# A change to a kernel

A Trainium2 kernel in Tile. Each change is traced through the code before it is run; then its result is given, and at the end why.

## The inputs

From the reference program:

~~~python
D_MODEL = 1024
BATCH = 1
SEQ = 256
DEPTH = 2
EPS = 1e-6
GLA_HEADS = 4
GLA_DK = 128
GLA_DV = 256
GLA_GATE_RANK = 16
GLA_GATE_TAU = 16.0
GLA_CHUNK = 64
GLA_PROJ = GLA_HEADS * (2 * GLA_DK + 2 * GLA_DV) + GLA_GATE_RANK
SWA_HEADS = 16
SWA_KV_HEADS = 4
SWA_GROUP = SWA_HEADS // SWA_KV_HEADS
SWA_HEAD_DIM = 64
SWA_WINDOW = 128
SWA_BLOCK = 128
ROT_DIM = SWA_HEAD_DIM // 4
ROPE_THETA = 500000.0
PEER_HEADS = 8
PEER_N_KEYS = 128
PEER_EXPERTS = PEER_N_KEYS * PEER_N_KEYS
PEER_TOPK = 16
PEER_QDIM = 256
PEER_BLOCK = 128
CHUNK = 64
Q_BLOCK = 128
D_FF = 4 * D_MODEL
A_HEADS = 4
A_DQK = 128
A_DV = D_MODEL // A_HEADS
B_HEADS = 8
B_NOPE = 128
B_ROPE = 64
B_VDIM = D_MODEL // B_HEADS
B_QLORA = 384
B_KVLORA = 256
ROPE_THETA_2 = 10000.0
N_A = DEPTH // 2
N_B = DEPTH - N_A
A_PROJ = A_HEADS * (2 * A_DQK + A_DV) + D_MODEL + 2 * A_HEADS
_drawn_inputs = setup_inputs
def setup_inputs(seed=0):
    out = dict(first_inputs(seed))
    for name, value in second_inputs(seed + 1).items():
        if name != "x":
            out[name + "_2"] = value
    return out
def setup_inputs(seed=0):
    import zlib
    import numpy as np
    out = dict(_drawn_inputs(seed))
    spreads = {}
    factors = {'norm_g': 3.314,
     'gla_b_g2': 4.359,
     'gla_norm_g': 7.062,
     'kv_mod_b': 6.407,
     'kv_norm_g': 8.0,
     'swa_sinks': 8.0,
     'mod_b_2': 2.682,
     'norm_g_2': 3.094,
     'a_head_norm_2': 8.0,
     'b_q_norm_2': 8.0,
     'kv_mod_b_2': 8.0,
     'kv_norm_2': 8.0,
     'kv_lora_norm_2': 8.0}
    for name, (base, spread) in spreads.items():
        noise = np.random.default_rng([zlib.crc32(name.encode()), seed]).standard_normal(out[name].shape)
        drawn = base * np.exp(spread * noise) if base else spread * noise
        out[name] = __import__('jax').numpy.asarray(drawn.astype(out[name].dtype))
    for name, factor in factors.items():
        out[name] = (out[name] * factor).astype(out[name].dtype)
    return out
~~~

## The kernel

This version passes the check below. Parts that the changes do not touch are left out, as marked.

~~~python
from collections import deque
from contextlib import ExitStack
import numpy as np
import concourse.bass as bass
import concourse.tile as tile
from concourse import act_sets, mybir
from concourse._compat import with_exitstack
F32 = mybir.dt.float32
F32R = mybir.dt.float32r
I32 = mybir.dt.int32
U32 = mybir.dt.uint32
AF = mybir.ActivationFunctionType
ALU = mybir.AluOpType
X = mybir.AxisListType.X
PSUM = bass.MemoryType.PSUM
TABLES = {n: i for i, n in enumerate(act_sets.set_names())}
T = 256
D = 1024
KD = D // 128
# ... lines 20 to 41 left out
):
    _cst(_n, _k)
def _constants():
    p = np.arange(128)
    f = np.arange(128)
    out = {}
    out["ident"] = np.eye(128)
    out["iota"] = np.tile(f, (128, 1))
    def rot(head, half):
        r = np.zeros((128, 128))
        for h in range(0, 128, head):
            for d in range(half):
                r[h + d, h + d + half] = -1.0
                r[h + d + half, h + d] = 1.0
        return r.T
    out["rot1"] = rot(64, 8)
    out["rot2"] = rot(64, 32)
    out["cmask"] = (p[:, None] <= f[None, :]) & (p[:, None] // 64 == f[None, :] // 64)
    swa = np.full((128, 384), NEG)
    swa[:, :128][p[:, None] >= f[None, :]] = 0.0
    m = np.arange(256)
    rel = p[:, None] + 128 - m[None, :]
    swa[:, 128:][(rel >= 0) & (rel < 128)] = 0.0
    out["swa"] = swa
    mla = np.full((128, 384), NEG)
    mla[:, :128][p[:, None] // 64 >= f[None, :] // 64] = 0.0
    mla[:, 128:][(128 + p[:, None]) // 64 >= m[None, :] // 64] = 0.0
    out["mla"] = mla
    sel = np.zeros((128, 4, 128))
    for h in range(4):
        sel[32 * h, h, :] = 1.0
    out["sel"] = sel.reshape(128, 512)
    return np.concatenate([out[n] for n in CONST if n != "_n"], 1).astype(np.float32)
def _inv_freqs():
    f = np.float32
    i1 = f(500000.0) ** (-np.arange(0, 16, 2, dtype=f) / f(16))
    i2 = f(10000.0) ** (-np.arange(0, 64, 2, dtype=f) / f(64))
    c1 = np.zeros(128, f)
    c2 = np.zeros(128, f)
    for h in range(0, 128, 64):
        c1[h:h + 8] = i1
        c1[h + 8:h + 16] = i1
        c2[h:h + 32] = i2
        c2[h + 32:h + 64] = i2
    return c1, c2
def _om(w):
    k, n = w.shape
    w = w.reshape(k // 128, 128, n // 128, 128)
    return [w[:, :, j].transpose(1, 0, 2).reshape(128, k) for j in range(n // 128)]
def _kom(w):
    k, n = w.shape
    b = w.reshape(k // 128, 128, n // 128, 128).transpose(1, 0, 2, 3).reshape(128, -1)
    return [b[:, i:i + 1024] for i in range(0, b.shape[1], 1024)]
def _km(w):
    return [w[k:k + 128] for k in range(0, w.shape[0], 128)]
def _pad(w, n):
    return np.concatenate([w, np.zeros((w.shape[0], n - w.shape[1]), w.dtype)], 1)
def _weight_chunks(a):
    c = []
    def zipped(*lists):
        return [x for group in zip(*lists) for x in group]
    w = a["gla_w_in"][0]
    c += zipped(_km(w[:, 2048:3072]), _km(w[:, 1024:2048]))
    c += _om(_pad(w[:, 3072:3088], 128))
    c += zipped(_om(w[:, 512:1024]), _om(w[:, :512]))
    c += _km(a["gla_w_out"][0])
    def peer(l):
        q = a["peer_w_q"][l]
        r = _kom(q[:, :384]) + _kom(q[:, 384:896]) + _om(q[:, 896:])
        u = a["peer_u"][l].reshape(128, 128, 8, 128)
        v = a["peer_v"][l].reshape(128, 128, 1024)
        r += [u[:, j].transpose(2, 1, 0).reshape(128, 1024) for j in range(128)]
        r += [v[:, j] for j in range(128)]
        return r
    c += peer(0)
    kv = a["kv_w"]
    c += _kom(kv)
    heads = []
    for j in range(8):
        lo = 8 * (j // 4) + j % 4
# ... lines 122 to 128 stand in the diff
        w1 = a["ffn_w1_2"][l]
        r = _kom(w1[:, :128 * GROUP])
        w1 = _om(w1)
        w2 = _km(a["ffn_w2_2"][l])
        r += w1[GROUP:LEAD]
        for j in range(32):
            r += w1[j + LEAD:j + LEAD + 1] + [w2[j]]
        return r
    w = a["a_w_in_2"][0]
    kq = [x for h in range(0, 512, 128) for x in (w[:, 512 + h:640 + h], w[:, h:h + 128])]
    c += _kom(np.concatenate([np.repeat(w[:, 3072:3080], 32, axis=1)] + kq[:2], 1))
    c += _km(w[:, 1024:2048])
    c += [x for m in kq[2:] for x in _om(m)]
    og = w[:, 2048:3072].reshape(4, 2, 128, 2, 512).transpose(3, 0, 2, 1, 4)
    c += [og[e, i].reshape(128, 1024) for e in range(2) for i in range(4)]
    c += _km(a["a_w_out_2"][0])
    c += ffn(0)
    wd = a["w_dkv_2"]
    c += _kom(np.concatenate([wd, wd[:, 256:320]], 1))
    c += _kom(a["b_w_qa_2"][0])
    wu = a["w_ukv_2"].reshape(256, 8, 256)
    kn = _om(wu[:, :, :128].reshape(256, 1024))
    c += [np.concatenate(kn[4 * i:4 * i + 4], 1) for i in range(2)]
    c += _km(wu[:, :, 128:].reshape(256, 1024))
    wb = a["b_w_qb_2"][0].reshape(384, 8, 192)
    for j in range(4):
        rope = np.concatenate([wb[:, 2 * j, 128:], wb[:, 2 * j + 1, 128:]], 1)
        c.append(np.concatenate(_om(rope) + _om(wb[:, 2 * j, :128]), 1))
        c += _om(wb[:, 2 * j + 1, :128])
    c += _km(a["b_w_o_2"][0])
    c += ffn(1)
    return c
def _widths():
    full = 1024
    w = [full] * (1 + 4 + 4 + 8 + 8 + 8)
    w += [full] * (16 + 128 + 128)
    w += [full] * (2 + 2 + 8 + 8)
    w += [full] * (16 + 128 + 128)
    w += [full] * (2 + 4 + 4 + 8 + 8 + 8 + 64)
    w += [full] * (3 + 3 + 2 + 2)
    w += [768, 384] * 4
    w += [full] * (8 + 64)
    return w
WIDTHS = _widths()
MOD_ORDER = []
def _mods(base, parts):
    for q in parts:
        MOD_ORDER.extend(range(base + 8 * q, base + 8 * q + 8))
for _k in range(8):
    MOD_ORDER.extend((8 + _k, _k))
_mods(0, (2, 4, 3, 5))
_mods(96, (1, 0))
_mods(48, (1, 0, 2, 4, 3, 5))
_mods(112, (1, 0, 2, 4, 3, 5))
_mods(208, (1, 0))
_mods(160, (1, 0, 2, 4, 3, 5))
def _mod_tiles(a):
    def rows(w):
        return w.T.reshape(-1, 128, D)
    every = [rows(a["mod_w"][0]), rows(a["mod_w"][1]), rows(a["kv_mod_w"]),
             rows(a["mod_w_2"][0]), rows(a["mod_w_2"][1]), rows(a["kv_mod_w_2"])]
    out = np.empty((224, 128, D), np.float32)
    starts = (0, 48, 96, 112, 160, 208)
    where = {n: i for i, n in enumerate(MOD_ORDER)}
    for s, r in zip(starts, every):
        for i in range(r.shape[0]):
            out[where[s + i]] = r[i]
    return out
def _columns(a):
    def col(v):
        return np.asarray(v).reshape(-1, 128).T
    i1, i2 = _inv_freqs()
    g = a["a_b_gates_2"][0]
    parts = {
        "modb": np.concatenate([col(a["mod_b"]), col(a["kv_mod_b"]), col(a["mod_b_2"]),
                                col(a["kv_mod_b_2"])], 1),
        "norm_g": col(a["norm_g"]), "kv_norm_g": col(a["kv_norm_g"]),
        "final_g": col(a["final_norm_g"]), "norm_g2": col(a["norm_g_2"]),
        "kv_norm2": col(a["kv_norm_2"]), "b_g2": col(a["gla_b_g2"]),
        "b_q_norm": col(a["b_q_norm_2"]), "kv_lora": col(a["kv_lora_norm_2"]),
# ... lines 209 to 214 left out
class Stream:
    RAW, HI, LO = 3, 3, 3
    def __init__(self, k, dram):
        self.k, self.nc, self.dram = k, k.nc, dram
        self.off = [0]
        for w in WIDTHS:
            self.off.append(self.off[-1] + 128 * w)
# ... lines 222 to 250 left out
    def next(self, budget=1400, prepare=True):
        i = self.at
        if prepare:
            self.prepare()
            self.k.pump(budget)
        self.at += 1
        return self.hi.pop(i), self.lo.pop(i)
class Region:
    def __init__(self, ap):
        self.ap, self.at, self.tags = ap, 0, {}
    def tile(self, shape, dtype, name=None, tag=None, bufs=1):
        n = int(np.prod(shape[1:]))
        key = tag or name
        if key not in self.tags:
            self.tags[key] = ([self.cut(n) for _ in range(bufs)], [0])
        tiles, at = self.tags[key]
        at[0] += 1
        t = tiles[at[0] % bufs]
        return t if dtype == F32 else t.bitcast(dtype)
# ... lines 270 to 273 left out
class Stats:
    def __init__(self, k, pool, dim, n, dst=None, tag=""):
        self.k, self.pool, self.dim, self.n, self.dst, self.tag = k, pool, dim, n, dst, tag
        self.seen, self.squares, self.ready, self.first = 0, deque(), deque(), True
        self.ss = k.pw([128, T])
    def add(self, src, scale=1.0):
        q = self.pool.tile([128, T], F32, name="sq", tag="sq" + self.tag, bufs=6)
        self.k.nc.scalar.activation(q, src, AF.Square, scale=scale)
        self.squares.append((self.seen, q))
        self.seen += 1
    def pairs(self, lag=0):
        while self.squares and self.squares[0][0] + lag < self.seen:
# ... lines 286 to 294 left out
            self.ready.append((i, q))
# ... lines 296 to 314 left out
class Fold:
    def __init__(self, k, pool, a, b, squares=None, name="xa", second=None, prep=()):
        self.k, self.a, self.second, self.prep = k, a, second, prep
# ... lines 318 to 321 left out
        if second is not None:
            self.stats.append(Stats(k, squares, D, KD, tag="2"))
# ... lines 324 to 329 left out
    def tile(self, d):
        nc, k = self.k.nc, self.k
        hi, lo = (t[:, d, :T] for t in self.x)
        a = self.a[:, d:d + 1]
        nc.scalar.activation(hi, k.x[:, d], AF.Copy, scale=a)
        for i, st in enumerate(self.stats):
            st.add(k.x[:, d], self.second[:, d:d + 1] if i else 1.0)
        self.end()
        self.late = lambda: nc.vector.scalar_tensor_tensor(lo, k.x[:, d], a, hi.bitcast(F32), op0=ALU.mult,
                                                           op1=ALU.subtract)
        if d % 2:
            for st in self.stats:
                st.pairs(2)
        k.prepare(self.prep, d)
# ... lines 344 to 358 left out
class Kernel:
    def __init__(self, ctx, tc, ins, out, dump=None, stop=None):
# ... lines 361 to 364 left out
        self.live = []
        self.later = ExitStack()
        self.dump_to, self.stop = dump or {}, stop
    def pump(self, budget):
        self.credit = min(self.credit + budget, 2 * budget)
        while self.credit > 0 and self.bg:
            cost = next(self.bg[0], None)
# ... lines 372 to 377 left out
        if self.mod_gen is not None:
            self.mod_due += self.mod_rate
            while self.mod_due >= 1 and self.mod_gen is not None:
                self.mod_due -= 1
                if next(self.mod_gen, None) is None:
# ... lines 383 to 385 left out
    def finish_mods(self):
        for _ in self.mod_gen or ():
            pass
        self.mod_gen = None
    def finish(self, gen):
        while gen in self.bg:
            for _ in self.bg[0]:
# ... lines 393 to 405 left out
    def pw(self, shape):
        return self.psum.tile(shape, F32, name="w", tag="w", bufs=4)
    def pacc(self):
        return [self.psum.tile([128, 512], F32, name="acc", tag="acc", bufs=4) for _ in range(4)]
# ... lines 410 to 418 left out
    def linear(self, out, x, chunk, n=KD, at=0):
        wh, wl = chunk
        for k in range(n):
            s = slice((at + k) * 128, (at + k + 1) * 128)
            self.mm3(out, (wh[:, s], wl[:, s]), (x[0][:, k], x[1][:, k]), k == 0, k == n - 1)
    def linears(self, outs, x, each=lambda: None):
        n = len(outs)
        for c in range(n):
            wh, wl = self.w.next()
            for k in range(8 * c // n, (8 * c + 7) // n + 1):
                js = [j for j in range(n) if 8 * c <= k * n + j < 8 * c + 8]
                for ws, xs in ((wh, x[0]), (wl, x[0]), (wh, x[1])):
                    for j in js:
                        i = k * n + j - 8 * c
                        self.nc.tensor.matmul(outs[j], ws[:, i * 128:(i + 1) * 128], xs[:, k],
                                              start=k == 0 and ws is wh and xs is x[0],
                                              stop=k == KD - 1 and xs is x[1], skip_group_check=True)
            each()
    def first_linears(self, outs, f):
        r = []
        left = [len(outs)]
        def each():
            left[0] -= 1
            if left[0] == 1:
                self.w.prepare()
                r.append(f.close())
        self.linears(outs, f.x, each)
        return r[0]
    def accumulate(self, acc, chunk, x, first, last, each=lambda d: None):
# ... lines 448 to 454 left out
    def tokens(self, acc, x, chunk, k, first, last):
        wh, wl = chunk
        for b in range(2):
            t = slice(b * 128, (b + 1) * 128)
            for (xs, ws, f, l) in ((0, 0, first, False), (0, 1, False, False), (1, 0, False, last)):
                for h in range(2):
                    s = slice(h * 512, (h + 1) * 512)
                    self.nc.tensor.matmul(acc[2 * b + h], x[xs][:, k, t], (wh, wl)[ws][:, s],
                                          start=f, stop=l, skip_group_check=True)
    def mods(self, lo, hi, pool, bufs, ahead=2, each=False, c=None):
# ... lines 465 to 477 left out
        for i in range(lo, hi):
# ... lines 479 to 481 left out
            self.nc.vector.scalar_tensor_tensor(t, t, 1.0, self.cact, op0=ALU.mult, op1=ALU.mult,
                                                accum_out=self.modc[:, n:n + 1])
            if each:
                self.nc.vector.tensor_add(self.modc[:, n:n + 1], self.modc[:, n:n + 1], self.col("modb", n))
            elif n % 8 == 7:
                self.nc.vector.tensor_add(self.modc[:, n - 7:n + 1], self.modc[:, n - 7:n + 1],
# ... lines 488 to 508 left out
    def gain(self, pool, sc, g, name):
        a = pool.tile([128, 8], F32, name=name, tag=name)
        self.nc.vector.scalar_tensor_tensor(a, self.modc[:, sc:sc + 8], 1.0, g, op0=ALU.add,
                                            op1=ALU.mult)
        return a
    def pair(self, pool, n, name, bufs=1):
# ... lines 515 to 523 left out
    def normed(self, pool, srcs, r, a, b, name, after=lambda d: None, prep=((0, 3, 3),)):
        nc = self.nc
        h = self.pair(pool, len(srcs), name) if isinstance(name, str) else name
        late = None
        for d, s in enumerate(srcs):
            late = self.normed_tile(pool, s, r, a[:, d:d + 1], None if b is None else b[:, d:d + 1], h, d, late)
            after(d)
            self.prepare(prep, d)
        late()
        return h
# ... lines 534 to 539 left out
    def columns(self, pool, r, name):
        p = self.pw([128, 2, 128])
# ... lines 542 to 563 left out
    def xs(self):
        return [self.x[:, d] for d in range(KD)]
    def split(self, pool, src, shape, name, bufs=2):
# ... lines 567 to 571 left out
    def evacuate(self, acc, dst):
        for i, (a, d) in enumerate(zip(acc, dst)):
            (self.nc.vector.tensor_copy if i % 2 else self.nc.scalar.copy)(d, a)
    def add_gated(self, acc, x, g, a, b, second=None, prep=()):
        self.folds = ExitStack()
        F = self.folds.enter_context(self.tc.tile_pool(name=f"fold{g}", bufs=1, side="right", reuse_waits="tile"))
        f = Fold(self, F, a, b, F, second=second, prep=prep)
        chunk = self.w.next(prepare=False)
        self.w.prepare(-1)
        f.shift()
        def each(d):
            self.nc.vector.scalar_tensor_tensor(self.x[:, d], self.part(acc, d), self.modc[:, g + d:g + d + 1],
# ... lines 584 to 588 left out
    def add_sandwich(self, pool, acc, x, g, gn):
        nc = self.nc
        gg = self.late.tile([128, 8], F32, name="gg", tag="gg")
        nc.vector.tensor_mul(gg, self.modc[:, g:g + 8], gn)
        y = self.late.tile([128, KD, T], F32, name="y", tag="y")
        chunk = self.w.next(prepare=False)
# ... lines 595 to 611 left out
    def refresh(self, s, between=lambda: None):
        y, r, _ = self.sandwich
# ... lines 614 to 617 left out
    def fold(self, pool, a, b, prep=()):
        f = Fold(self, pool, a, b, pool, prep=prep)
# ... lines 620 to 673 left out
    def rotate(self, pool, ps, rot, cos, sin, outs, xs=None):
        nc = self.nc
        if xs is None:
            xs = pool.tile([128, T], F32, name="rx", tag="rx", bufs=3)
            nc.scalar.copy(xs, ps)
        yield
        p = self.pw([128, T])
        nc.tensor.matmul(p, rot, xs, start=True, stop=True)
        t = pool.tile([128, T], F32, name="rt", tag="rt", bufs=2)
        nc.vector.tensor_mul(t, p, sin)
        nc.vector.tensor_mul(xs, xs, cos)
        for part, dst in outs:
            nc.vector.tensor_add(dst[part], xs[part], t[part])
        yield
    def run(self):
        nc, tc, ctx = self.nc, self.tc, self.ctx
        self.wpool = ctx.enter_context(tc.tile_pool(name="wpool", bufs=1))
        self.keep = ctx.enter_context(tc.tile_pool(name="keep", bufs=1))
        self.psum = ctx.enter_context(tc.tile_pool(name="psum", bufs=1, space=PSUM))
# ... lines 693 to 699 left out
        self.modc = self.keep.tile([128, 224], F32, name="modc")
# ... lines 701 to 720 left out
    def step(self):
        for g in list(self.live):
            try:
                next(g)
            except StopIteration:
                self.live.remove(g)
# ... lines 727 to 733 left out
    def head_out(self, o2, h, out, g):
        nc = self.nc
        p = self.pw([128, 2, T])
# ... lines 737 to 747 left out
    def states(self, kd, v, dec, S, width):
        nc = self.nc
        for n in range(3):
            p = self.pw([128, width])
# ... lines 752 to 765 left out
    def gla(self):
        with self.tc.tile_pool(name="gla", bufs=1, reuse_waits="tile") as P:
            self._gla(P)
    def _gla(self, P):
# ... lines 770 to 774 left out
        for _ in range(3):
            next(mods)
        w.load(2)
        self.r = self.rstd(P, self.xs(), D, self.act_c)
        h = self.pair(P, KD, "h")
        og, acc = [self.pw([128, 512]) for _ in range(4)], self.pacc()
        ga = P.tile([128, 8], F32, name="ga")
        for k in range(KD):
            next(mods)
            next(mods)
# ... lines 785 to 787 left out
            nc.vector.scalar_tensor_tensor(ga[:, k:k + 1], self.modc[:, 8 + k:9 + k], 1.0, self.col("norm_g", k),
                                           op0=ALU.add, op1=ALU.mult)
            w.high(2 * k + 1)
            low = self.normed_tile(P, self.x[:, k], self.r, ga[:, k:k + 1], self.modc[:, k:k + 1], h, k,
# ... lines 792 to 795 left out
            self.tokens(og, h, w.next(prepare=False), k, k == 0, k == KD - 1)
# ... lines 797 to 803 left out
            self.tokens(acc, h, w.next(prepare=False), k, k == 0, k == KD - 1)
# ... lines 805 to 840 left out
        def gates(i):
            s = slice(2 * i, 2 * i + 2)
            e1, e2, e3, bb = E1[:, s], E2[:, s], E3[:, s], b[:, s]
            z = self.pw([128, 2, T])
# ... lines 845 to 868 left out
        def head(hd):
# ... lines 870 to 874 left out
            pt = self.pw([128, 2, 128])
            for t in range(2):
                nc.tensor.transpose(pt[:, t], E3[:, hd, t * 128:(t + 1) * 128], self.ident)
            ps = self.pw([128, 2, 128])
# ... lines 879 to 892 left out
            po = self.pw([128, 2, 256])
# ... lines 894 to 906 left out
        acc = self.pacc()
        starts = {1: [gates(0)], 2: [gates(1)], 6: [head(0)], 7: [head(1)], 8: [head(2)], 9: [head(3)]}
        for n in range(19):
            if n == 7:
                self.mod_rate = 1.75
            if n < 9:
                p = self.pw([128, T])
                self.linear(p, h, w.next())
# ... lines 915 to 922 left out
            else:
                i = n - 12
                self.accumulate(acc, w.next(), (oT[0][:, i], oT[1][:, i]), i == 0, False)
            self.live += starts.get(n, [])
            self.step()
        self.finish_mods()
        self.add_gated(acc, (oT[0][:, 7], oT[1][:, 7]), 16, self.gain(P, 32, self.col("norm_g", 8, 8), "ua"),
                       self.modc[:, 24:32], prep=())
    def peer(self, l):
        nc, tc, w = self.nc, self.tc, self.w
        base = 48 * l
        with tc.tile_pool(name=f"peer{l}", bufs=1, reuse_waits="tile") as Q, ExitStack() as first:
            AG = [None, Q.tile([128, 128 - self.NA, T], F32, name="AG")]
            with tc.tile_pool(name=f"peeru{l}", bufs=1, reuse_waits="tile") as P:
                self._peer_u(P, AG, l, base, first)
            with tc.tile_pool(name=f"peerv{l}", bufs=1, reuse_waits="tile") as P:
# ... lines 939 to 941 left out
                for j in range(127):
# ... lines 943 to 947 left out
                    if j == self.NA + 14:
# ... lines 949 to 957 left out
                        if l == 0:
                            scratch = [AG[1][:, i] for i in range(3)]
                            scratch[0] = scratch[0].bitcast(I32)
                            self.bg.append(self.rope("inv1", *self.rotary, scratch))
                    self.accumulate(acc, w.next(), wp.pop(j), j == 0, False)
                self.finish_mods()
                self.tables("natural_log_exp_and_others")
                if l == 0:
                    a = self.gain(P, 104, self.col("kv_norm_g", 0, 8), "na")
                    self.add_gated(acc, wp.pop(127), base + 40, a, self.modc[:, 96:104], prep=((0, 4, 4),))
                else:
                    a = self.gain(P, 120, self.col("norm_g2", 0, 8), "na")
                    nc.vector.tensor_mul(a, a, self.col("final_g", 0, 8))
                    self.add_gated(acc, wp.pop(127), base + 40, a, self.modc[:, 112:120],
                                   root, prep=((0,3,4),))
# ... lines 973 to 975 left out
    def _peer_u(self, P, AG, l, base, front):
# ... lines 977 to 1014 left out
        def topk_head(hd):
# ... lines 1016 to 1029 left out
            for n, (s, b) in enumerate(each):
# ... lines 1031 to 1033 left out
            for n, (s, b) in enumerate(each):
# ... lines 1035 to 1037 left out
            for n, (s, b) in enumerate(each):
                nc.vector.tensor_reduce(IS[:, b, s, hd], eq[:, n], axis=X, op=ALU.add)
            yield 1350
        def topk_end():
# ... lines 1042 to 1055 left out
            for b in range(2):
                p = self.pw([128, 3, 128])
# ... lines 1058 to 1065 left out
        acc = self.pacc()
# ... lines 1067 to 1107 left out
        def query(i, p, r=None):
            q = Z.tile([128, T], F32, "q", bufs=4)
            if r is None:
                nc.scalar.copy(q, p)
            else:
                self.folded(R, p, r, q)
            yield
            ps = self.pw([128, 2, 128])
            for b in range(2):
                nc.tensor.matmul(ps[:, b], q[:, b * 128:(b + 1) * 128], sk[:, i % 2], start=True, stop=True)
            nc.scalar.copy(S[:, :, i // 2, i % 2], ps)
            if i % 2:
                self.bg.append(topk_head(i // 2))
                if i == 15:
                    self.bg.append(TK)
            yield
        TK, PL = topk_end(), place()
        outs = [self.pw([128, T + 2]) for _ in range(3)]
        r = self.first_linears(outs, self.f)
        self.folds.close()
        self.later.close()
        AG[0] = front.enter_context(tc.tile_pool(name=f"first{l}", bufs=1, side="right", reuse_waits="tile")
                                    ).tile([128, self.NA, T], F32, name="AGf")
        def first(d):
            if 0 <= d < 0 + 3:
                self.live.append(query(d - 0, outs[d - 0], r))
                next(self.live[-1])
        self.normed(R, self.xs(), r, a, self.modc[:, base + 24:base + 32], h, first, ((0,1,3),(1,4,6)))
        outs = [b[:, :T] for b in acc]
        self.linears(outs, h)
        for i, p in enumerate(outs):
            self.live.append(query(3 + i, p))
        self.step()
        for i in range(7, 16):
            p = self.pw([128, T])
            if i == 9:
                self.tables("gelu_and_others")
            self.linear(p, h, w.next(1800))
            self.live.append(query(i, p))
            self.step()
        def evac(j, p):
            n = done["tokens"]
            if n < T:
                nc.scalar.activation(self.ag(AG, j)[:, n:], p[:, n:], AF.Gelu)
            if n:
                ge = P.tile([128, T], F32, name="ge", tag="ge", bufs=2)
                nc.scalar.activation(ge[:, :n], p[:, :n], AF.Gelu)
                ag = self.ag(AG, j)
                nc.vector.tensor_mul(ag[:, :n], ag[:, :n], ge[:, :n])
            done["tiles"] = j + 1
        prev = None
        for j in range(128):
            if j == 90:
                self.finish(TK)
            if TK not in self.bg and not self.live and PL is not None:
                if next(PL, None) is None:
                    PL = None
            ch = w.next()
            p = self.pw([128, T])
            self.linear(p, h, ch)
            self.step()
            if prev is not None:
                evac(*prev)
            prev = (j, p)
        evac(*prev)
        for _ in PL or ():
            pass
    def swa(self):
        with self.tc.tile_pool(name="swa", bufs=1, reuse_waits="tile") as P:
            self._swa(P)
    def _swa(self, P):
        nc, w = self.nc, self.w
        rot = self.const("rot1", P)
        mask = self.const("swa", P)
        kz = P.tile([128, 4, T], F32, name="kz")
        nc.gpsimd.memset(kz, 0.0)
        vz = P.tile([128, 4, 2, 128], F32, name="vz")
        nc.gpsimd.memset(vz, 0.0)
        a2 = self.gain(P, 56, self.col("norm_g", 16, 8), "qa")
        f = self.f
# ... lines 1188 to 1194 stand in the diff
        vs = P.tile([128, 2, T], F32, name="vs")
        def keys(i):
            self.folded(P, outs[i], r, ks[:, i])
            yield
            yield from self.rotate(P, None, rot, cos, sin, [(slice(0, 64), kz[:, 2 * i]),
                                                            (slice(64, 128), kz[:, 2 * i + 1])], ks[:, i])
        def values(i):
            self.folded(P, outs[2 + i], r, vs[:, i])
            yield
            p = self.pw([128, 2, 128])
            for b in range(2):
                nc.tensor.transpose(p[:, b], vs[:, i, b * 128:(b + 1) * 128], self.ident)
            for g in range(2):
                c = slice(64 * g, 64 * g + 64)
                nc.scalar.copy(vz[:, 2 * i + g, :, c], p[:, :, c])
            yield
        self.live += [keys(0), keys(1), values(0), values(1)]
        oT = self.pair(P, 8, "oT")
        def attend(j, p):
            q = P.tile([128, T], F32, name="q", tag="q", bufs=4)
            yield from self.rotate(P, p, rot, cos, sin, [(slice(0, 128), q)])
            sm = P.tile([128, 2, 384], F32, name="sm", tag="sm", bufs=4)
            st = P.tile([128, 2, 12], F32, name="st", tag="st", bufs=4)
            kv = 2 * (j // 4)
            heads = (8 * (j // 4) + j % 4, 8 * (j // 4) + j % 4 + 4)
            for e in range(2):
                ps = self.pw([128, 384])
                nc.tensor.matmul(ps[:, 0:128], q[:, 0:128], kz[:, kv + e, 0:128], start=True, stop=True)
                nc.tensor.matmul(ps[:, 128:384], q[:, 128:256], kz[:, kv + e], start=True, stop=True)
                nc.vector.scalar_tensor_tensor(sm[:, e], ps, 0.125, mask, op0=ALU.mult, op1=ALU.add)
            yield from self.softmax(P, sm, st, [self.col("sinks", hd) for hd in heads])
            pT = yield from self.transposed(P, sm)
            po = self.pw([128, T])
            for e in range(2):
                nc.tensor.matmul(po[:, :128], vz[:, kv + e, 0], pT[e][:, 0], start=e == 0, stop=e == 1)
            for e in range(2):
                nc.tensor.matmul(po[:, 128:], vz[:, kv + e, 0], pT[e][:, 1], start=e == 0, stop=False)
# ... lines 1232 to 1251 stand in the diff
                       self.gain(P, 80, self.col("norm_g", 24, 8), "ua"), self.modc[:, 72:80], prep=())
    def softmax(self, P, sm, st, sinks):
        nc = self.nc
        rm = st[:, :, 0:3]
        parts = [(e, b, (slice(0, 128), slice(128, 384))[b]) for e in range(2) for b in range(2)]
        nc.vector.tensor_reduce(rm, sm.rearrange("p e (m k) -> p e m k", m=3), axis=X, op=ALU.max)
        nc.vector.tensor_tensor(rm[:, :, 1:2], rm[:, :, 1:2], rm[:, :, 2:3], op=ALU.max)
        if sinks is not None:
            for e in range(2):
                nc.vector.tensor_scalar(rm[:, e, 0:2], rm[:, e, 0:2], sinks[e], None, op0=ALU.max)
            for e in range(2):
                nc.vector.tensor_scalar(st[:, e, 8:10], rm[:, e, 0:2], sinks[e], -1.0, op0=ALU.subtract,
                                        op1=ALU.mult)
        nc.vector.tensor_scalar(st[:, :, 4:6], rm[:, :, 0:2], -1.0, None, op0=ALU.mult)
        yield
        for e, b, s in parts:
            nc.scalar.activation(sm[:, e, s], sm[:, e, s], AF.Exp, bias=st[:, e, 4 + b:5 + b],
                                 accum_out=st[:, e, 6 + b:7 + b])
        if sinks is not None:
            nc.scalar.activation(st[:, :, 8:10], st[:, :, 8:10], AF.Exp)
            nc.vector.tensor_add(st[:, :, 6:8], st[:, :, 6:8], st[:, :, 8:10])
        nc.vector.reciprocal(st[:, :, 10:12], st[:, :, 6:8])
        yield
        for e, b, s in parts:
            nc.scalar.activation(sm[:, e, s], sm[:, e, s], AF.Copy, scale=st[:, e, 10 + b:11 + b])
        yield
    def transposed(self, P, sm):
        nc, out = self.nc, []
        for e in range(2):
            pt = self.pw([128, 3, 128])
            for m in range(3):
                nc.tensor.transpose(pt[:, m], sm[:, e, m * 128:(m + 1) * 128], self.ident)
            t = P.tile([128, 3, 128], F32, name="pT", tag="pT", bufs=4)
            nc.scalar.copy(t, pt)
            out.append(t)
        yield
        return out
    def final_norm(self):
        for d in range(KD):
            self.nc.vector.scalar_tensor_tensor(self.x[:, d], self.x[:, d], self.col("final_g", d), self.r,
                                                op0=ALU.mult, op1=ALU.mult)
            yield 700
    def mlstm(self):
        with self.tc.tile_pool(name="mlstm", bufs=1, reuse_waits="tile") as P, ExitStack() as later:
            self._mlstm(P, later)
    def _mlstm(self, P, later):
        nc, w = self.nc, self.w
        H = 4
        cmask = self.const("cmask", P)
        sel = self.const("sel", P)
        reset = P.tile([128, 4, 64], F32, name="reset")
        nc.gpsimd.memset(reset, 1.0)
        nc.gpsimd.memset(reset[:, :, 0:1], 0.0)
        low = P.tile([128, 4, 64], F32, name="low")
        nc.gpsimd.memset(low, 0.0)
        nc.gpsimd.memset(low[:, :, 0:1], -3.0e38)
        kd = P.tile([128, H, 2, 2, 128], F32, name="kd")
        nc.gpsimd.memset(kd, 0.0)
        qz = P.tile([128, H, 2, 2, 128], F32, name="qz")
        nc.gpsimd.memset(qz, 0.0)
        v = P.tile([128, 2, H, 258], F32, name="v")
        nc.gpsimd.memset(v[:, :, :, 256:258], 1.0)
        mp = P.tile([128, 5], F32, name="mp")
        nc.gpsimd.memset(mp, 0.0)
        ip = P.tile([128, 4, 64], F32, name="ip")
        fp = P.tile([128, 4, 64], F32, name="fp")
        flat = lambda t: t.rearrange("p c s -> p (c s)")
        ks = P.tile([128, H, T], F32, name="ks")
        qs = P.tile([128, H, T], F32, name="qs")
        A = P.tile([128, 4, 64], F32, name="A")
        B = P.tile([128, 4, 64], F32, name="B")
        rows = P.tile([128, 2, 4, 64], F32, name="rows")
        M, W = rows[:, 0], rows[:, 1]
        three = P.tile([128, 2, 4, 64], F32, name="three")
        wk, fl = three[:, 0], three[:, 1]
        cc = P.tile([128, 3, 2, H], F32, name="cc")
        ss = P.tile([128, H, 2], F32, name="ss")
        rr = P.tile([128, H, 2], F32, name="rr")
        dn = P.tile([128, H, 2], F32, name="dn")
        dec = P.tile([128, H, 4], F32, name="dec")
        def gates():
# ... lines 1333 to 1354 left out
            for i, t in enumerate((A, wk, fl)):
                p = self.pw([128, 2, 128])
# ... lines 1357 to 1360 left out
        def head(hd):
            pb = self.pw([128, 512])
# ... lines 1363 to 1375 left out
            pt = self.pw([128, 2, 128])
            for t in range(2):
                nc.tensor.transpose(pt[:, t], ks[:, hd, t * 128:(t + 1) * 128], self.ident)
            ps = self.pw([128, 2, 128])
# ... lines 1380 to 1393 left out
            po = [self.pw([128, 258]) for _ in range(2)]
# ... lines 1395 to 1419 left out
        outs = [self.pw([128, T + 2]) for _ in range(2)]
        outs += [self.psum.tile([128, 512], F32, name="acc", tag="acc", bufs=4)[:, :T + 2] for _ in range(2)]
# ... lines 1422 to 1442 left out
        h = self.normed(P, self.xs(), r, a, self.modc[:, 112:120], "h", products)
# ... lines 1444 to 1446 left out
        acc = self.pacc()
        for k in range(KD):
            self.tokens(acc, h, w.next(), k, k == 0, k == KD - 1)
            if k == 0:
                self.start_mods(self.mods(186, 200, P, 3, 2, c="c2"), 0.7)
            if k == 1:
                self.live.append(gates())
            self.step()
# ... lines 1455 to 1457 left out
        for n in range(6):
            p = self.pw([128, T])
            self.linear(p, h, w.next())
# ... lines 1461 to 1465 left out
            if n in starts:
                self.live.append(starts.pop(n))
            self.step()
        for e in range(2):
            acc = [self.psum.tile([128, 512], F32, name="acc", tag="acc", bufs=4) for _ in range(2)]
            for c in range(4):
                wh, wl = w.next()
                for kk in range(2):
                    k, s = 2 * c + kk, slice(512 * kk, 512 * kk + 512)
                    for b in range(2):
                        t = slice(b * 128, (b + 1) * 128)
                        for m, (x, y) in enumerate(((0, wh), (0, wl), (1, wh))):
                            nc.tensor.matmul(acc[b], h[x][:, k, t], y[:, s], start=k == 0 and m == 0,
                                             stop=k == KD - 1 and m == 2, skip_group_check=True)
                self.step()
# ... lines 1481 to 1484 left out
            self.live += [gated(2 * e), gated(2 * e + 1)]
        acc = self.pacc()
        for i in range(7):
            self.accumulate(acc, w.next(), (oT[0][:, i], oT[1][:, i]), i == 0, False)
            self.step()
        assert not self.live
        self.finish_mods()
        self.add_sandwich(P, acc, (oT[0][:, 7], oT[1][:, 7]), 112 + 16, self.col("norm_g2", 8, 8))
    def ffn(self, l):
        nc, w = self.nc, self.w
        base = 112 + 48 * l
        with self.tc.tile_pool(name=f"ffn{l}", bufs=1, reuse_waits="tile") as P:
            a = self.gain(P, base + 32, self.col("norm_g2", 32 * l + 16, 8), "fa")
            f = self.fold(P, a, self.modc[:, base + 24:base + 32], ((1,4,6),))
            def square(p):
# ... lines 1500 to 1505 left out
                y.append((h, l))
# ... lines 1507 to 1509 left out
            outs = [self.pw([128, T + 2]) for _ in range(3)]
            outs.append(self.psum.tile([128, 512], F32, name="acc", tag="acc", bufs=4)[:, :T + 2])
            r = self.first_linears(outs, f)
            y = deque()
            def linear():
                p = self.pw([128, T + 2])
                self.linear(p, f.x, w.next())
                return p
            live = [square(p) for p in outs]
            for n in (0, 1, 0, 0):
                next(live[n])
            w.prepare()
            for n in (1, 1, 2, 3, 2, 3, 2, 3):
                next(live[n])
            def up():
                p = linear()
                w.high(w.at + w.HI)
                up = square(p)
                next(up)
                next(up)
                return up
            for j in range(31):
# ... lines 1532 to 1537 left out
                chunk = w.next()
                if j + LEAD < 32:
                    next(last)
# ... lines 1541 to 1543 left out
            if l == 1:
                self.sandwich[2](5, 6, 7)
                for i, d in enumerate((0, 2, 4, 6)):
# ... lines 1547 to 1549 left out
    def mla(self):
        with self.tc.tile_pool(name="mla", bufs=1, reuse_waits="tile") as P:
            self._mla(P)
    def _mla(self, P):
# ... lines 1554 to 1559 left out
        a2 = self.gain(P, 168, self.col("norm_g2", 32, 8), "qa")
        f = self.fold(P, a1, self.modc[:, 208:216], ())
# ... lines 1562 to 1564 left out
        f2 = Fold(self, P, a2, self.modc[:, 160:168], name="xb", prep=())
# ... lines 1566 to 1572 left out
        outs2 = [self.pw([128, T + 2]) for _ in range(2)] + banks[3:]
# ... lines 1574 to 1585 left out
        self.live.append(parts())
        self.linears(outs2, f2.x, self.step)
# ... lines 1588 to 1592 left out
        for i in range(2):
            ch = w.next()
            for j in range(2):
                p = self.psum.tile([128, 2, T], F32, name="acc", tag="acc", bufs=4)
                for e in range(2):
                    self.linear(p[:, e], cn, ch, 2, 4 * j + 2 * e)
                k = 4 * i + 2 * j
                nc.vector.tensor_tensor(kn[:, k:k + 2], p, rk[:, None, :].to_broadcast([128, 2, T]), op=ALU.mult)
            self.step()
        for j in range(3):
            self.folded(P, outs2[j], r, qa[:, j])
# ... lines 1604 to 1608 left out
        acc = self.pacc()
        for k in range(2):
            self.tokens(acc, cn, w.next(), k, k == 0, k == 1)
# ... lines 1612 to 1615 left out
        def attend(j, p, q2):
            qr = P.tile([128, T], F32, name="qr", tag="qr", bufs=3)
            yield from self.rotate(P, p, rot, cos, sin, [(slice(0, 128), qr)])
            sm = P.tile([128, 2, 384], F32, name="sm", tag="sm", bufs=4)
            st = P.tile([128, 2, 12], F32, name="st", tag="st", bufs=4)
            for e in range(2):
                hd = 2 * j + e
                ps = self.pw([128, 384])
                nc.tensor.matmul(ps[:, 0:128], q2[:, e, 0:128], kn[:, hd, 0:128], start=True, stop=False)
                nc.tensor.matmul(ps[:, 0:128], qr[:, 0:128], kr[:, e, 0:128], start=False, stop=True)
                nc.tensor.matmul(ps[:, 128:384], q2[:, e, 128:256], kn[:, hd], start=True, stop=False)
                nc.tensor.matmul(ps[:, 128:384], qr[:, 128:256], kr[:, e], start=False, stop=True)
                for b, s in enumerate((slice(0, 128), slice(128, 384))):
                    nc.vector.scalar_tensor_tensor(sm[:, e, s], ps[:, s], rqc[:, b:b + 1], mask[:, s],
                                                   op0=ALU.mult, op1=ALU.add)
            yield from self.softmax(P, sm, st, None)
            pT = yield from self.transposed(P, sm)
            for e in range(2):
                hd = 2 * j + e
                s = slice(hd * 128, (hd + 1) * 128)
                po = self.pw([128, T])
                nc.tensor.matmul(po[:, :128], v[:, 0, s], pT[e][:, 0], start=True, stop=True)
                nc.tensor.matmul(po[:, 128:], v[:, 0, s], pT[e][:, 1], start=True, stop=False)
                nc.tensor.matmul(po[:, 128:], v[:, 1, s], pT[e][:, 2], start=False, stop=True)
                nc.scalar.copy(oT[0][:, hd], po)
                nc.vector.tensor_sub(oT[1][:, hd], po, oT[0][:, hd].bitcast(F32))
            yield
        for j in range(4):
            q2 = P.tile([128, 2, T], F32, name="q2", tag="q2", bufs=3)
            ch = w.next()
            pr = self.pw([128, T])
            self.linear(pr, qn, ch, 3, 0)
            p = self.pw([128, T])
            self.linear(p, qn, ch, 3, 3)
            self.live.append(attend(j, pr, q2))
            self.step()
# ... lines 1652 to 1654 left out
            p = self.pw([128, T])
            self.linear(p, qn, w.next(), 3, 0)
# ... lines 1657 to 1660 left out
            self.step()
        acc = self.pacc()
        for j in range(7):
            self.accumulate(acc, w.next(), (oT[0][:, j], oT[1][:, j]), j == 0, False)
            self.step()
        assert not self.live
# ... lines 1667 to 1697 left out
~~~

## The check

Each version is built for the chip and then run in the instruction-level simulator with its race detector on. The run must end, and the outputs must be finite and agree with the reference within bounds. A version can fail by a data race, a semaphore race, a deadlock, NaN or inf, wrong values, a read of memory that it has not written, or a refusal by the build. The simulator fills memory that was never written with NaN and refuses most reads of bytes that still belong to an earlier tile. Tile gives a tile its slot at its first write; tiles of one tag take their slots in the order in which the code first writes them, while other ready work may be reordered; a deadlock over slots is found when the kernel is built.

## Change 1, to the kernel above

~~~diff
--- before.py
+++ after.py
@@ -122,7 +122,7 @@
         heads += [lo, lo + 4]
     wq = a["swa_w_q"][0].reshape(D, 16, 64)[:, heads].reshape(D, D)
     wo = a["swa_w_out"][0].reshape(16, 64, D)[heads].reshape(D, D)
-    c += _kom(wq[:, :256]) + _om(wq[:, 256:])
+    c += _kom(wq[:, :384]) + _om(wq[:, 384:])
     c += _km(wo)
     c += peer(1)
     def ffn(l):
@@ -1188,7 +1188,7 @@
         outs = [self.pw([128, T + 2]) for _ in range(3)]
         outs.append(self.psum.tile([128, 512], F32, name="acc", tag="acc", bufs=4)[:, :T + 2])
         r = self.first_linears(outs, f)
-        h = self.normed(P, self.xs(), r, a2, self.modc[:, 48:56], "h")
+        h = self.normed(P, self.xs(), r, a2, self.modc[:, 48:56], "h", prep=((0,3,3),))
         self.folds.close()
         cos, sin = self.rotary
         ks = P.tile([128, 2, T], F32, name="ks")
@@ -1232,20 +1232,23 @@
                 nc.tensor.matmul(po[:, 128:], vz[:, kv + e, 1], pT[e][:, 2], start=False, stop=e == 1)
             nc.scalar.copy(oT[0][:, j], po)
             nc.vector.tensor_sub(oT[1][:, j], po, oT[0][:, j].bitcast(F32))
-            yield
-        outs2 = [self.psum.tile([128, T], F32, name="acc", tag="acc", bufs=4) for _ in range(2)]
+        outs2 = [self.psum.tile([128, T], F32, name="acc", tag="acc", bufs=4) for _ in range(3)]
         self.linears(outs2, h, self.step)
-        self.live += [attend(j, p) for j, p in enumerate(outs2)]
+        self.live += [attend(j, p) for j, p in enumerate(outs2[:2])]
         self.step()
+        self.step()
+        p = outs2[2]
         acc = self.pacc()
-        for n in range(2, 15):
+        for n in range(3, 15):
             if n < 8:
-                p = self.pw([128, T])
-                self.linear(p, h, w.next())
-                self.live.append(attend(n, p))
+                q = self.pw([128, T])
+                self.linear(q, h, w.next())
             else:
                 i = n - 8
                 self.accumulate(acc, w.next(), (oT[0][:, i], oT[1][:, i]), i == 0, False)
+            if n < 9:
+                self.live.append(attend(n - 1, p))
+                p = q
             self.step()
         assert not self.live
         self.add_gated(acc, (oT[0][:, 7], oT[1][:, 7]), 48 + 16,
~~~

### Trace

1. Hunks in order.
 - `_weight_chunks`: `_kom(wq[:, :384]) + _om(wq[:, 384:])` in place of a split at 256. It changes the order of bytes in the SWA query chunks.
 - `normed(...)` gains `prep=((0,3,3),)`, a weight-preparation argument.
 - `attend` loses its last `yield`, so it has one generator stage fewer.
 - `outs2` grows from 2 to 3 tiles of PSUM tag `acc` (bufs=4). `linears` then runs on three outputs.
 - `attend` is started for `outs2[:2]` only, `self.step()` runs twice, and `p = outs2[2]` is kept.
 - The loop starts at 3, the projection goes to `q` (tag `w`, bufs=4), and `attend(n - 1, p)` is appended one trip late, while `n < 9`.

2. Chunk layout. `_kom` on 1024x384 reshapes to (8,128,3,128) and yields 128x3072, cut into 3 chunks of 1024, where block k*3+j holds k-tile k of output j. `_om(wq[:, 384:])` gives 5 chunks, for heads-pairs 3 to 7. The total is 3+5=8, as 2+6=8 before, and every chunk is 1024 wide, so the `[full] * (... 8 + 8)` row of `_widths` and the stream offsets still fit.

3. `linears` with n=3.
 - c=0: k runs over range(0, 7//3+1) = 0..2. k=0 and k=1 take j=0,1,2; k=2 takes j=0,1 (indices 6,7).
 - c=1: k runs 2..5, with indices 8..15. k=2 takes j=2 (i=0), k=3 and k=4 take all, and k=5 takes j=0 (i=7).
 - c=2: k runs 5..7, with indices 16..23.
 Each output gets all of k=0..7 once, and i=k*3+j-8c matches the `_kom` block. `start` is true only for k=0, `wh`, `x[0]`. The Trainium skill says `first_mm` clears bits over the whole bank; each output has its own bank because PSUM tiles are padded to a bank, so one group cannot clear another's bits.

4. Do the later chunks meet the right heads? The loop takes n=3..7 from `_om`, which are output tiles 3..7, then `wo` for n=8..14 and one in `add_gated`. Calls to `w.next`: 3+5+7+1=16, against 2+6+7+1=16. The stream stays aligned with `peer(1)`.

5. The `prep` argument: the signature of `normed` reads `prep=((0, 3, 3),)`. The new text passes the same value, so nothing changes there.

6. Stages of `attend`, counted by calls of `next`. Call 1: `nc.scalar.copy(xs, ps)`. Call 2: rotation matmul and `q`. Call 3: scores and maxima. Call 4: Exp. Call 5: Copy with scale. Call 6: `transposed`. Call 7: `po`, then `oT[0][:, j]` and `oT[1][:, j]`, now ending in StopIteration. `step` catches that and removes the generator, iterating over `list(self.live)`, so removal skips nobody.

7. Is each `oT[:, i]` written before `accumulate` reads it? attend(0) and attend(1) get two steps before the loop and five at n=3..7, making 7; they are read at n=8 and n=9. attend(2) is appended at n=3, ends at n=9 and is read at n=10. attend(6) is appended at n=7, ends at the step of n=13 and is read at n=14. attend(7) is appended at n=8 and steps at n=8..14, which is exactly 7, so `assert not self.live` holds. Its output is read by `add_gated` after the loop. Keeping the old `yield` would have left attend(7) alive; its removal is what makes the count fit.

8. The carried names. At n=3, `q` is head 3, attend(2, outs2[2]) is appended, then `p = q`. At n=4, attend(3) gets head 3's tile. At n=7, attend(6) gets tile 6 and p becomes tile 7. At n=8 no new `q` is made; attend(7, p) uses tile 7, and the following `p = q` has no later use. `attend` binds its own `q` and takes `p` as a parameter, so closures do not pick up the loop names.

9. Keys and values. `keys` writes `kz` on its third call and `values` writes `vz` on its second. `linears` now calls `self.step` three times, so both are written before any `attend` starts, and attend's first read of `kz` is its third call. `outs[0..3]` are read at the first of those steps, as before.

10. Slots of `acc`. First writes run in order: `outs[3]`, `outs2[0]`, `outs2[1]`, `outs2[2]`, then the four of `pacc()`. With four slots, the three of `outs2` and `outs[3]` coexist. The `pacc` tiles are first written at n=8. `outs2[0]` and `outs2[1]` are copied out before the loop and `outs2[2]` at n=3's step. None of those reads waits on a `pacc` tile, so there is no cycle.

11. Could slots of `w` deadlock, since `q` is now held across a whole step? In code order, tile 3 is written at n=3 and read by attend(3)'s first call at the end of n=4's step. In between, tile 4 is written and older generators take temporaries: here four `ps` and the rotation product, for later tiles `pt` and `po` too. Each temporary is read by scalar or vector code straight after its matmuls, before the next one is written. The peak in code order is therefore two held tiles plus one temporary, 3 of 4. The scheduler takes slots from a free pool, so the code order itself is a schedule that completes. The copy that frees a held tile needs that tile's matmuls and an `rx` slot.

12. Slots in the SBUF pool. `rx` (bufs=3) lives over calls 1 and 2: at most two older ones when a third is taken. `sm` (bufs=4) lives from call 3 to call 6. Numbering steps from the start of attend(0), step 6 has attends 0 and 1 at call 6, 2 at call 4 and 3 at call 3: four tiles, and in steady state also four. At the next entry the oldest has already been transposed. `pT` (bufs=4): attends 0 and 1 take four at step 6 and read them at step 7; attend(2) takes its two at step 8. `st` follows `sm`, with its last read at call 5. `q` lives over calls 2 and 3. All fit.

13. Rotation tables: `cos` and `sin` are written by background work in lines partly left out. keys(0) first reads them at the third step, now after three `w.next` calls instead of two, so not sooner. The attends read them after three calls as before.

14. New operand legality: `outs2[2]` is PSUM read by ScalarE `copy`, a legal reader. Its matmul writes one bank of 256 fp32 columns.

15. Weighing. No step leaves a read ahead of its write, a lost chunk or a full tag. The riskiest new access is the late read of `p` by attend(n-1) while the next `q` occupies another `w` slot; it closes on bufs=4 against a peak of 3. The tightest count is attend(7) with exactly seven steps, closed by the removed `yield`. The forecast is a pass, with residual doubt over the left-out pump and preparation code.

Verdict before the run: it passes the check (chance of passing: 89 in 100).

### Result

The version passed the check.

## Why change 1 passed

A near version read memory that it had not written, or went out of bounds:

~~~text
RuntimeError: Attempt to read data for sbuf tensor oTh_12734 (id: 1615) accessed memory that's potentially conflicting with
  - AG_1469 (line 935, id: 223)
~~~

From that version to this one:

~~~diff
--- before.py
+++ after.py
@@ -1189,5 +1189,5 @@
         outs.append(self.psum.tile([128, 512], F32, name="acc", tag="acc", bufs=4)[:, :T + 2])
         r = self.first_linears(outs, f)
-        h = self.normed(P, self.xs(), r, a2, self.modc[:, 48:56], "h", prep=((0,0,2),(1,4,5)))
+        h = self.normed(P, self.xs(), r, a2, self.modc[:, 48:56], "h", prep=((0,3,3),))
         self.folds.close()
         cos, sin = self.rotary
@@ -1236,4 +1236,5 @@
         self.linears(outs2, h, self.step)
         self.live += [attend(j, p) for j, p in enumerate(outs2[:2])]
+        self.step()
         self.step()
         p = outs2[2]
~~~

It holds because every head's column of `oT` is written, in code order, before `accumulate` takes it. `attend` now needs seven calls of `next`, and writes `oT[0][:, j]` and `oT[1][:, j]` on the seventh.

The easiest place to break is head 0. It gets two calls from the two `self.step()` lines before the loop and five at n=3 to 7. The seventh therefore falls at the end of n=7, and n=8 reads `oT[0][:, 0]`. Head 1 has the same count and is read one trip later. Heads 2 to 6 are appended at n=j+1, end at n=j+7 and are read at n=j+8. Head 7 ends at n=14, before `add_gated`.

The near version had only one `self.step()` there. Head 0's seventh call then came at the end of n=8, after that trip's `accumulate` had read column 0. Its message, a read of `oTh_12734` that conflicts with `AG_1469`, fits: the column was not yet written, and the bytes had last belonged to a peer tile. The message names no column; by the counts above, column 0 is the only one that the near version reads before its write. The other differing line, `prep`, handles weight chunks and now equals the default.

The rule comes from the check as printed and the message: most reads of bytes that still belong to an earlier tile are refused, this one among them.

On a chip. No chip run of this version is shown, and a pass in the simulator leaves that open.

The trace in hindsight. The forecast was right. Step 7 decided it: "two steps before the loop and five at n=3..7, making 7" is the count that the near version lacks by one.

Step 15 is false in "The tightest count is attend(7)". attend(0) is as tight: exactly seven calls, the last at n=7, read at n=8; attends 2 to 6 also end one trip before their read. attend(0) is the one that fails when a step before the loop is removed, while attend(7) still gets its seven. Step 15 also put the greatest risk on the `w` slot of `p`, not on this read.

The pass settles the doubt about left-out pump and preparation code for this run. Steps 7 and 13 rest partly on left-out lines: the body of `accumulate` and the writer of `cos` and `sin`.

To carry over. When a change moves where generators are started or drops a `yield`, count the `next` calls each one gets before the first read of what it writes, above all for the earliest ones, whose calls come from explicit `step` lines before the loop.
